# A change to a kernel

A Trainium2 kernel in Tile for eight cores. Each change is traced through the code before it is run; then its result is given, and at the end why.

## The inputs

From the reference program:

~~~python
D_MODEL = 1024
BATCH = 1
SEQ = 512
DEPTH = 2
CHUNK = 64
EPS = 1e-6
NEG_INF = -1e30
N_BRANCH = 3
BR_WIDTH = 512
SGU_BLOCK = 128
SGU_GROUPS = 8
SGU_GROUP_DIM = BR_WIDTH // SGU_GROUPS
MLA_HEADS = 8
MLA_NOPE = 64
MLA_ROPE = 32
MLA_V = 64
MLA_QK = MLA_NOPE + MLA_ROPE
MLA_Q_RANK = 256
MLA_KV_RANK = 128
ROPE_BASE = 10000.0
Q_BLOCK = 128
CA_HEADS = 8
CA_HEAD_DIM = BR_WIDTH // CA_HEADS
LEFT_CHUNKS = 8
BAND = (LEFT_CHUNKS + 1) * CHUNK
REL_CLIP = 128
IN_WIDTHS = (BR_WIDTH, BR_WIDTH, BR_WIDTH,
             MLA_Q_RANK, MLA_KV_RANK, MLA_ROPE, BR_WIDTH,
             BR_WIDTH, BR_WIDTH, BR_WIDTH, BR_WIDTH,
             N_BRANCH * D_MODEL)
D_IN = sum(IN_WIDTHS)
kernel_name = "hybrid_sgu_mla_chunkattn_streaming"
_drawn_inputs = setup_float32
def setup_float32(seed: int = 0) -> dict:
    key = jax.random.key(0)
    ks = jax.random.split(key, 16)
    f32 = jnp.float32
    L, D = DEPTH, D_MODEL
    nrm = lambda k, shape, s: jax.random.normal(k, shape, f32) * s
    return {
        "x": jax.random.normal(ks[0], (BATCH, SEQ, D), f32),
        "w_in": nrm(ks[1], (L, D, D_IN), D ** -0.5),
        "pre_g": 1.0 + nrm(ks[2], (L, D), 0.1),
        "post_g": 1.0 + nrm(ks[3], (L, D), 0.1),
        "sgu_ln_g": 1.0 + nrm(ks[4], (L, BR_WIDTH), 0.1),
        "sgu_ln_b": nrm(ks[5], (L, BR_WIDTH), 0.02),
        "sgu_w": nrm(ks[6], (L, SGU_GROUPS, SGU_BLOCK, SGU_BLOCK), SGU_BLOCK ** -0.5),
        "sgu_b": 1.0 + nrm(ks[7], (L, SGU_GROUPS, SGU_BLOCK), 0.1),
        "mla_q_norm_g": 1.0 + nrm(ks[8], (L, MLA_Q_RANK), 0.1),
        "mla_kv_norm_g": 1.0 + nrm(ks[9], (L, MLA_KV_RANK), 0.1),
        "mla_w_uq": nrm(ks[10], (L, MLA_Q_RANK, MLA_HEADS * MLA_QK), MLA_Q_RANK ** -0.5),
        "mla_w_ukv": nrm(ks[11], (L, MLA_KV_RANK, MLA_HEADS * (MLA_NOPE + MLA_V)), MLA_KV_RANK ** -0.5),
        "ca_rel_bias": nrm(ks[12], (L, CA_HEADS, 2 * REL_CLIP + 1), 0.5),
        "w_branch": nrm(ks[13], (L, N_BRANCH, BR_WIDTH, D), BR_WIDTH ** -0.5),
        "gate_b": nrm(ks[14], (L, N_BRANCH, D), 0.1),
        "w_out": nrm(ks[15], (L, D, D), D ** -0.5),
    }
def setup_float32(seed=0):
    import zlib
    import numpy as np
    out = dict(_drawn_inputs(seed))
    spreads = {}
    factors = {'sgu_ln_b': 4.672, 'mla_q_norm_g': 4.733, 'mla_kv_norm_g': 2.946}
    for name, (base, spread) in spreads.items():
        noise = np.random.default_rng([zlib.crc32(name.encode()), seed]).standard_normal(out[name].shape)
        drawn = base * np.exp(spread * noise) if base else spread * noise
        out[name] = __import__('jax').numpy.asarray(drawn.astype(out[name].dtype))
    for name, factor in factors.items():
        out[name] = (out[name] * factor).astype(out[name].dtype)
    return out
def setup_inputs():
    return {k: jnp.asarray(v).astype(jnp.bfloat16) for k, v in setup_float32(0).items()}
~~~

## The kernel

This version passes the check below.

~~~python
import numpy as np
import concourse.bass as bass
from concourse.replica_groups import CoreAddress, get_dma_mask_from_physical, logical_to_physical_core_id
from concourse import mybir
BF = mybir.dt.bfloat16
F32 = mybir.dt.float32
H16 = mybir.dt.float16
AF = mybir.ActivationFunctionType
ALU = mybir.AluOpType
AX = mybir.AxisListType
W = ("core_a", "core_b", "hbm")
G = [list(range(8))]
EPS = 1e-6
DEPTH = 4
L = 2
OFF = dict(u=0, v=512, za=1024, lat=1536, zb=1952, q=2464, k=2976, vc=3488, zc=4000, g=4512)
def input_shard_spec():
    return {
        "x": (None, W, None),
        "sgu_w": (None, W, None, None),
        "sgu_b": (None, W, None),
        "sgu_ln_g": (None, W),
        "sgu_ln_b": (None, W),
        "mla_w_uq": (None, None, W),
        "mla_w_ukv": (None, None, W),
        "ca_rel_bias": (None, W, None),
    }
def _consts():
    import ml_dtypes
    bf = ml_dtypes.bfloat16
    eye = np.eye(128, dtype=np.float32)
    anti = eye[::-1].copy()
    mask = np.zeros((128, 128), np.float32)
    mask[:64, 64:] = -1e30
    cb = np.concatenate([eye, anti, mask], axis=1).astype(bf)
    i = np.arange(128)
    pair = (i[:, None] % 64 == i[None, :] % 64).astype(np.float32)
    inv = (np.float32(10000.0) ** (-np.arange(16, dtype=np.float32) / np.float32(16))).astype(np.float32)
    ang = (np.arange(512, dtype=np.float32)[:, None] * inv[None, :]).astype(np.float32)
    cos, sin = np.cos(ang), np.sin(ang)
    tok = np.concatenate([cos, cos, -sin, sin], axis=1).astype(np.float32)
    ch = (np.concatenate([cos.T, cos.T, -sin.T, sin.T], axis=0) * 96 ** -0.5).astype(np.float32)
    return cb, pair, tok, ch
def kernel(tc, ins, outs):
    nc = tc.nc
    cb_np, pair_np, tok_np, ch_np = _consts()
    cb_d = nc.inline_tensor(cb_np, name="cst_bf")
    pair_d = nc.inline_tensor(pair_np, name="cst_pair")
    tok_d = nc.inline_tensor(tok_np, name="cst_tok")
    ch_d = nc.inline_tensor(ch_np, name="cst_ch")
    sp = nc.sync
    act = nc.scalar
    dve = nc.vector
    pool_e = nc.gpsimd
    pe = nc.tensor
    pid = nc.sync.partition_id()
    import contextlib
    with contextlib.ExitStack() as st:
        st.enter_context(nc.allow_non_contiguous_dma(reason="small strided parameter loads"))
        P = st.enter_context(tc.sbuf_pool(name="persist", bufs=1))
        Wk = st.enter_context(tc.sbuf_pool(name="work", bufs=2))
        W3 = st.enter_context(tc.sbuf_pool(name="work3", bufs=3))
        W1 = st.enter_context(tc.sbuf_pool(name="work1", bufs=1))
        ps_big = st.enter_context(tc.psum_pool(name="ps_big", bufs=2))
        ps_pv = st.enter_context(tc.psum_pool(name="ps_pv", bufs=1))
        ps_s = st.enter_context(tc.psum_pool(name="ps_s", bufs=2))
        ps_pt = st.enter_context(tc.psum_pool(name="ps_pt", bufs=2))
        ps_o = st.enter_context(tc.psum_pool(name="ps_o", bufs=1))
        st.enter_context(tc.manual_schedule(engines={mybir.EngineType.PE, mybir.EngineType.DVE, mybir.EngineType.Activation, mybir.EngineType.Pool, mybir.EngineType.SP}))
        def T(shape, dt, name):
            return P.tile(shape, dt, name=name)
        def big(name, dt=F32, shape=(128, 512)):
            return ps_big.tile(list(shape), dt, name=name, tag="big")
        wz = T([128, 128], BF, "wz")
        dve.memset(wz[:], 0.0)
        x0 = T([128, 512], BF, "x0")
        cb = T([128, 384], BF, "cb")
        pgr = T([16, 128], BF, "pgr")
        pair = T([128, 128], F32, "pair")
        for h in range(2):
            sp.dma_start(out=x0[h * 64:(h + 1) * 64, :], in_=ins["x"][0, :, h * 512:(h + 1) * 512])
        act.dma_start(out=cb[:], in_=cb_d[:, :])
        act.dma_start(out=pgr[:], in_=ins["pre_g"].rearrange("l (k p) -> (l k) p", p=128))
        act.dma_start(out=pair[:], in_=pair_d[:, :])
        warm_act = T([128, 1], F32, "warm_act")
        act.activation(warm_act[:], wz[:, 0:1], AF.Exp)
        ident, anti, mask = cb[:, 0:128], cb[:, 128:256], cb[:, 256:384]
        ones = T([64, 128], BF, "ones")
        dve.memset(ones[:], 1.0)
        mhalf = T([128, 8], F32, "mhalf")
        dve.memset(mhalf[:], -0.5)
        invn = T([128, 1], F32, "invn")
        dve.memset(invn[0:64, :], 1.0 / 256)
        dve.memset(invn[64:128, :], 1.0 / 128)
        def warm(t, n, cols=512):
            for _ in range(n):
                pe.matmul(t[:, 0:cols], wz[:], wz[:].unsqueeze(1).to_broadcast((128, cols // 128, 128)), start=True, stop=True)
        lat0 = big("lat")
        warm(lat0, 6)
        preg = T([128, L, 8], BF, "preg")
        ident16 = T([128, 128], H16, "ident16")
        w = ins["w_in"]
        wlat, whead, wg, wbr, wout = {}, {}, {}, {}, {}
        par = {}
        chain = []
        hold = []
        def ld(out, in_):
            x = sp.dma_start(out=out, in_=in_)
            while hold:
                tc.add_manual_dep(x.ins, hold.pop().ins.name, mybir.DependencyInfo(mybir.DependencyClass.Sync, mybir.DependencyReason.DATA), reason="weights behind an exchange")
            if len(chain) >= DEPTH:
                tc.add_manual_dep(x.ins, chain[-DEPTH].ins.name, mybir.DependencyInfo(mybir.DependencyClass.Sync, mybir.DependencyReason.DATA), reason="weight queue depth")
            chain.append(x)
            return x
        def load_lat(l):
            wlat[l] = T([128, 8, 416], BF, f"wlat{l}")
            src = w[l, :, OFF["lat"]:OFF["lat"] + 416].rearrange("(k p) c -> p k c", p=128)
            for k in (0, 2, 4, 6):
                ld(wlat[l][:, k:k + 2, :], src[:, k:k + 2, :])
        def load_head(l, names):
            if l not in whead:
                whead[l] = W1.tile([128, 8, 512], BF, name=f"whead{l}", tag=f"whead{l}")
            for nm in names:
                i = ["q", "k", "u", "za", "zb", "zc", "v", "vc"].index(nm)
                ld(whead[l][:, :, i * 64:(i + 1) * 64],
                   w[l, :, bass.ds(pid * 64 + OFF[nm], 64)].rearrange("(k p) c -> p k c", p=128))
        def load_gate(l):
            wg[l] = T([128, 8, 384], BF, f"wg{l}")
            for k in (0, 2, 4, 6):
                ld(wg[l][:, k:k + 2, :], w[l, k * 128:(k + 2) * 128, bass.ds(pid * 384 + OFF["g"], 384)].rearrange("(k p) c -> p k c", p=128))
        def load_br(l, n):
            wbr[l, n] = T([128, 4, 1024], BF, f"wbr{l}_{n}")
            src = ins["w_branch"][l, n].rearrange("(R i1 i0) d -> i1 R i0 d", R=8, i1=4)
            for i1 in range(4):
                ld(wbr[l, n][:, i1, :], src[i1])
        def load_out(l, k0, k1):
            if k0 == 0:
                wout[l] = W1.tile([128, 8, 1024], BF, name="wout")
            for k in range(k0, k1):
                ld(wout[l][:, k, :], ins["w_out"][l, k * 128:(k + 1) * 128, :])
        def sm(name, shape, src, dt=BF):
            t = T(shape, dt, name)
            sp.dma_start(out=t[:], in_=src)
            return t
        load_head(0, ["q", "k"])
        tokcs = T([128, 64], F32, "tokcs")
        sp.dma_start(out=tokcs[64:128, :], in_=tok_d[bass.ds(pid * 64, 64), :])
        scr = nc.dram_tensor("relx", [L, 512], BF)
        rel = ins["ca_rel_bias"]
        sp.dma_start(out=scr[:, 0:257], in_=rel[:, 0, :])
        sp.dma_start(out=scr[:, 257:512].unsqueeze(2), in_=rel[:, 0, 256:257].unsqueeze(2).to_broadcast((L, 255, 1)))
        rc_a = sm("relc", [128, L], rel[:, 0, 256:257].rearrange("l o -> o l").to_broadcast((128, L)))
        qng = sm("qng", [128, L, 2], ins["mla_q_norm_g"].rearrange("l (k p) -> p l k", p=128))
        kvg = sm("kvg", [128, L], ins["mla_kv_norm_g"].rearrange("l p -> p l"))
        H_a = T([128, L, 2, 128], BF, "hank")
        wuq_a = T([128, L, 2, 128], BF, "wuq")
        wukv_a = T([128, L, 128], BF, "wukv")
        ws_a = T([128, L, 128], BF, "ws")
        chcs = T([128, 512], F32, "chcs")
        lnb_a = T([128, L, 64], BF, "lnb")
        sgb_a = T([64, L, 128], BF, "sgb")
        lng_a = T([64, L], BF, "lng")
        gb_a = T([128, L, 3], BF, "gb")
        pg_a = T([128, L, 512], BF, "postg")
        gbf = ins["gate_b"].rearrange("l n d -> l (n d)")
        def load_hank(l):
            sp.dma_start(out=H_a[:, l, :, :], in_=bass.AP(tensor=scr[:, :].tensor, offset=1 + 512 * l, ap=[[1, 128], [128, 2], [1, 128]]))
        def load_up(l):
            sp.dma_start(out=wuq_a[:, l, :, 0:96], in_=ins["mla_w_uq"][l].rearrange("(k p) c -> p k c", p=128))
            sp.dma_start(out=wukv_a[:, l, :], in_=ins["mla_w_ukv"][l])
        def load_ws(l):
            sp.dma_start(out=ws_a[:, l, :], in_=ins["sgu_w"][l, 0])
        def load_post(l):
            for h in range(2):
                sp.dma_start(out=pg_a[h * 64:(h + 1) * 64, l, :], in_=ins["post_g"][l:l + 1, h * 512:(h + 1) * 512].to_broadcast((64, 512)))
        def load_after(l):
            if l == 0:
                load_head(0, ["vc", "v"])
                load_hank(0)
                load_lat(0)
                load_head(0, ["u", "za"])
                load_up(0)
                sp.dma_start(out=chcs[64:128, :], in_=ch_d[:, :])
                load_head(0, ["zb", "zc"])
                load_ws(0)
                sp.dma_start(out=lnb_a[:], in_=ins["sgu_ln_b"][:, :].unsqueeze(0).to_broadcast((128, L, 64)))
                sp.dma_start(out=sgb_a[:], in_=ins["sgu_b"].rearrange("l o t -> o l t").to_broadcast((64, L, 128)))
                sp.dma_start(out=lng_a[:], in_=ins["sgu_ln_g"].rearrange("l c -> c l"))
                for i in range(L):
                    sp.dma_start(out=gb_a[:, i, :], in_=gbf[i, bass.ds(pid * 384, 384)].rearrange("(m p) -> p m", p=128))
                load_gate(0)
                load_br(0, 0)
                load_br(0, 2)
                load_hank(1)
                load_ws(1)
                load_br(0, 1)
                load_post(0)
                load_out(0, 0, 5)
            else:
                load_head(1, ["u", "za"])
                load_up(1)
                load_head(1, ["zb", "zc"])
                load_gate(1)
                load_br(1, 0)
                load_br(1, 2)
                load_post(1)
                load_br(1, 1)
                load_out(1, 0, 8)
        def prep(l):
            d = par[l]
            pt = ps_pt.tile([128, 512], BF, name="pt_ws", tag="pt")
            pe.transpose(pt[:, 0:128], ws_a[:, l], ident)
            wsT = T([128, 128], BF, f"wsT{l}")
            d["wsT"] = wsT
            dve.tensor_copy(wsT[:], pt[:, 0:128])
            pool_e.affine_select(out=wsT[:], in_=wsT[:], pattern=[[1, 128]], compare_op=ALU.is_ge, fill=0.0, base=0, channel_multiplier=-1)
            lngf = T([64, 1], F32, f"lngf{l}")
            pool_e.tensor_copy(lngf[:], lng_a[:, l:l + 1])
            d["lng"] = lngf
        def prep_g(l):
            d = par[l]
            gbh = T([128, 3], F32, f"gbh{l}")
            d["gbh"] = gbh
            pool_e.tensor_scalar(gbh[:], gb_a[:, l], 0.5, None, op0=ALU.mult)
        def prep_up(l):
            d = par[l]
            wuq = wuq_a[:, l]
            pool_e.tensor_copy(wuq[:, :, 96:112], wuq[:, :, 80:96])
            pool_e.tensor_copy(wuq[:, :, 112:128], wuq[:, :, 64:80])
            d["wuq"], d["wukv"] = wuq, wukv_a[:, l]
        def prep2(l):
            d = par[l]
            pw = ps_pt.tile([128, 512], F32, name="pw", tag="pt")
            pe.matmul(pw[0:64, 0:128], lnb_a[:, l], d["wsT"][:], start=True, stop=True)
            B2 = T([64, 128], F32, f"B2{l}")
            dve.tensor_tensor(B2[:], pw[0:64, 0:128], sgb_a[:, l], op=ALU.add)
            d["B2"] = B2
        def prep_lat(l):
            lg = T([128, 4], F32, f"lg{l}")
            dve.memset(lg[:], 1.0)
            dve.tensor_copy(lg[:, 0:1], qng[:, l, 0:1])
            dve.tensor_copy(lg[:, 2:3], qng[:, l, 1:2])
            dve.tensor_copy(lg[:, 1:2], kvg[:, l:l + 1])
            return lg
        def prep_bias(l):
            pb = ps_pt.tile([128, 512], F32, name="pb_rel", tag="pt")
            for i in range(2):
                pe.matmul(pb[:, i * 128:(i + 1) * 128], H_a[:, l, i, :], anti, start=True, stop=True)
            bias = T([128, 512], BF, f"bias{l}")
            rcf = T([128, 1], F32, f"rcf{l}")
            dve.tensor_copy(rcf[:], rc_a[:, l:l + 1])
            dve.memset(bias[:, 0:256], 0.0)
            dve.tensor_scalar(bias[:, 0:256], bias[:, 0:256], rcf[:], None, op0=ALU.add)
            dve.tensor_copy(bias[:, 256:384], pb[:, 128:256])
            dve.tensor_tensor(bias[:, 384:512], pb[:, 0:128], mask, op=ALU.add)
            return bias
        def rms_small(ss_ap, name):
            tot = ps_s.tile([128, 512], F32, name=f"tot_{name}", tag="s")
            pe.matmul(tot[:, 0:1], pair[:], ss_ap, start=True, stop=True)
            a = Wk.tile([128, 1], F32, name="rms_a")
            dve.tensor_scalar(a[:], tot[:, 0:1], 1.0 / 1024, EPS, op0=ALU.mult, op1=ALU.add)
            r = Wk.tile([128, 1], F32, name="rms_r")
            pool_e.tensor_tensor(r[:], a[:], mhalf[:, 0:1], op=ALU.pow)
            return r
        class Fill:
            def __init__(self):
                self.q = []
            def add(self, fn):
                self.q.append(fn)
            def __call__(self, n):
                for _ in range(min(n, len(self.q))):
                    self.q.pop(0)()
        lgs, biases, fins = {}, {}, []
        def layer_body(l, x_h, x_b, lat):
            H = H16
            xr = [W1.tile([128, 8, 4, 64], BF, name=f"xr{h}", tag=f"xr{h}") for h in range(2)]
            xs = W1.tile([128, 8, 512], H, name="xs", tag="xs")
            xrep = T([128, 8, 64], BF, f"xrep{l}")
            latT = T([128, 8, 3, 64], H, f"latT{l}")
            kT = T([128, 512], H, f"kT{l}")
            krr = T([128, 512], H, f"krr{l}")
            vsr = T([128, 8, 8], F32, f"vsr{l}")
            gr = T([128, 8, 3, 64], H, f"gr{l}")
            yr = [T([128, 4, 64], BF, f"yr{l}_{n}") for n in range(3)]
            outs_ = [xr[0][:], xr[1][:], xrep[:], latT[:], krr[64:128, :], vsr[:], gr[:]] + [y[:] for y in yr]
            with tc.collective(replica_groups=G, shared_outs=outs_, sems=11) as cc:
                sems = list(cc.sems)
                def send(pairs, **kw):
                    s = sems.pop(0)
                    m = 0
                    for (dst, src), pat in pairs:
                        m += cc.remote_dma_broadcast_einops(dst, src, remote_sem=s, **pat)
                    return lambda: cc.wait_inc(s, m, acquire=[dst for (dst, _), _ in pairs])
                return layer_in(l, x_h, x_b, lat, send, xr, xs, xrep, latT, kT, krr, vsr, gr, yr)
        def layer_in(l, x_h, x_b, lat, send, xr, xs, xrep, latT, kT, krr, vsr, gr, yr):
            H = H16
            xT = [T([128, 4, 64], BF, f"xT{l}_{h}") for h in range(2)]
            pT = ps_pt.tile([128, 4, 128], BF, name="pT_x", tag="pt")
            for j in range(4):
                pe.transpose(pT[:, j, :], x_b[:, j * 128:(j + 1) * 128], ident)
            ss = Wk.tile([128, 1], F32, name="ss")
            junk = W1.tile([128, 512], BF, name="junk")
            act.activation(junk[:], x_b[:], AF.Square, accum_out=ss[:])
            if l == 0:
                pg_ps = ps_s.tile([128, 512], F32, name="pg_ps", tag="s")
                pe.matmul(pg_ps[:, 0:16], pgr[:], ident[0:16, 0:16], start=True, stop=True)
                dve.tensor_copy(preg[:].rearrange("p l k -> p (l k)"), pg_ps[:, 0:16])
            def cols(h):
                dve.tensor_tensor(xT[h][:], pT[:, :, h * 64:(h + 1) * 64],
                                  preg[:, l, h * 4:(h + 1) * 4].unsqueeze(2).to_broadcast((128, 4, 64)), op=ALU.mult)
            cols(0)
            w0 = send([((xr[0][:], xT[0][:]), dict(repeat="R p k t -> S p R k t"))])
            r = rms_small(ss[:], f"x{l}")
            cols(1)
            warm(lat, 4)
            if l == 0:
                dve.tensor_copy(ident16[:], ident)
            dgr = Wk.tile([64, 64], BF, name="dgr")
            dve.tensor_scalar(dgr[:], ident[0:64, 0:64], r[0:64], None, op0=ALU.mult)
            if l > 0:
                x_h = x_h()
            prp = ps_s.tile([128, 512], F32, name="prp", tag="s")
            pe.matmul(prp[:, 0:64], ones[:], dgr[:], start=True, stop=True)
            rown = T([128, 64], BF, f"rown{l}")
            hold.append(act.copy(rown[:], prp[:, 0:64]))
            load_after(l)
            xn = W1.tile([128, 512], H, name="xn")
            dve.tensor_scalar(xn[:], x_h[:], r[:], None, op0=ALU.mult)
            w2 = send([((xrep[:], rown[:]), dict(repeat="R p t -> S p R t"))])
            w1 = send([((xr[1][:], xT[1][:]), dict(repeat="R p k t -> S p R k t"))])
            w0()
            w2()
            w1()
            warm(lat, 1)
            xTn = T([128, 8, 64], H, f"xTn{l}")
            pTn = ps_pt.tile([128, 4, 128], H, name="pT_xn", tag="pt")
            for j in range(4):
                pe.transpose(pTn[:, j, :], xn[:, j * 128:(j + 1) * 128], ident16[:])
            for h in range(2):
                dve.tensor_tensor(xTn[:, h * 4:(h + 1) * 4, :], pTn[:, :, h * 64:(h + 1) * 64],
                                  preg[:, l, h * 4:(h + 1) * 4].unsqueeze(2).to_broadcast((128, 4, 64)), op=ALU.mult)
            def scale(k):
                dve.tensor_tensor(xs[:, k, :].rearrange("p (R t) -> p R t", R=8), xr[k // 4][:, :, k % 4, :], xrep[:], op=ALU.mult)
            lc = {}
            def lat_mm():
                for k in range(8):
                    pe.matmul(lat[0:64, 0:256], xTn[:, k, :], wlat[l][:, k, 0:256], start=(k == 0), stop=(k == 7))
                    pe.matmul(lat[64:128, 0:160], xTn[:, k, :], wlat[l][:, k, 256:416], start=(k == 0), stop=(k == 7))
            def lat_1():
                ssl = Wk.tile([128, 1], F32, name="ssl")
                act.activation(junk[0:64, 0:256], lat[0:64, 0:256], AF.Square, accum_out=ssl[0:64])
                act.activation(junk[64:128, 0:128], lat[64:128, 0:128], AF.Square, accum_out=ssl[64:128])
                latn = lc["n"] = T([128, 256], H, f"latn{l}")
                dve.memset(latn[64:128, 192:256], 0.0)
                t1 = Wk.tile([128, 32], F32, name="t1")
                t2 = Wk.tile([128, 32], F32, name="t2")
                dve.tensor_tensor(t1[64:128, :], lat[64:128, 128:160], tokcs[64:128, 0:32], op=ALU.mult)
                dve.tensor_tensor(t2[64:128, 0:16], lat[64:128, 144:160], tokcs[64:128, 32:48], op=ALU.mult)
                dve.tensor_tensor(t2[64:128, 16:32], lat[64:128, 128:144], tokcs[64:128, 48:64], op=ALU.mult)
                for e in range(2):
                    dve.tensor_tensor(latn[64:128, 128 + 32 * e:160 + 32 * e], t1[64:128, :], t2[64:128, :], op=ALU.add)
                al = Wk.tile([128, 1], F32, name="al")
                dve.tensor_scalar(al[:], ssl[:], invn[:], EPS, op0=ALU.mult, op1=ALU.add)
                rl = lc["r"] = Wk.tile([128, 1], F32, name="rl")
                pool_e.tensor_tensor(rl[:], al[:], mhalf[:, 0:1], op=ALU.pow)
            def lat_2():
                latn, rl = lc["n"], lc["r"]
                dve.tensor_scalar(latn[0:64, :], lat[0:64, 0:256], rl[0:64], None, op0=ALU.mult)
                dve.tensor_scalar(latn[64:128, 0:128], lat[64:128, 0:128], rl[64:128], None, op0=ALU.mult)
            def lat_3():
                lt = T([128, 4, 64], H, f"lt{l}")
                pL = ps_pt.tile([128, 4, 64], H, name="pL", tag="pt")
                for j in range(2):
                    pe.transpose(pL[:, 2 * j:2 * j + 2, :], lc["n"][:, j * 128:(j + 1) * 128], ident16[:])
                dve.tensor_tensor(lt[:], pL[:], lgs[l][:].unsqueeze(2).to_broadcast((128, 4, 64)), op=ALU.mult)
                wl = send([((latT[:], lt[:, 0:3, :]), dict(repeat="R p j t -> S p R j t")),
                           ((krr[64:128, :], lt[0:64, 3, :]), dict(repeat="R p t -> S p (R t)"))])
                wl()
            if l > 0:
                lat_mm()
            pqk = big("pqk")
            warm(pqk, 3)
            for k in range(4):
                scale(k)
            if l > 0:
                lat_1()
            for k in range(4, 8):
                scale(k)
            if l > 0:
                lat_2()
            if l == L - 1:
                fin = W1.tile([128, 8, 512], BF, name="fin", tag="whead0")
                pool_e.memset(fin[:].rearrange("p a b -> p (a b)").bitcast(F32), 0.0)
                fins.append(fin)
            for k in range(8):
                pe.matmul(pqk[:], whead[l][:, k, 0:128], xs[:, k, :], start=(k == 0), stop=(k == 7))
            if l == 0:
                lgs[0] = prep_lat(0)
                biases[0] = prep_bias(0)
            qT = W1.tile([64, 512], H, name="qTc")
            kTc = W1.tile([64, 512], H, name="kTc")
            act.mul(qT[:], pqk[0:64, :], 0.125)
            act.copy(kTc[:], pqk[64:128, :])
            pv = ps_pv.tile([128, 4, 128], F32, name="pv", tag="pv")
            for b in range(4):
                if b == 1 and l > 0:
                    lat_3()
                for k in range(8):
                    pe.matmul(pv[:, b, :], xs[:, k, b * 128:(b + 1) * 128], whead[l][:, k, 384:512], start=(k == 0), stop=(k == 7))
            vc = W1.tile([128, 4, 64], H, name="vc")
            act.copy(vc[:], pv[:, :, 64:128])
            vsb = W1.tile([128, 4, 64], F32, name="vsb")
            act.copy(vsb[:], pv[:, :, 0:64])
            fill = Fill()
            late = []
            def group(name, wt, c0, done, last=False):
                t = {}
                def one(k):
                    if k == 0:
                        t["t"] = big(name)
                    pe.matmul(t["t"][:], wt[:, k, c0:c0 + 128], xs[:, k, :], start=(k == 0), stop=(k == 7))
                    if k == 7:
                        late.append(lambda: done(t["t"])) if last else done(t["t"])
                for k in range(8):
                    fill.add(lambda k=k: one(k))
            th = W1.tile([128, 512], H, name="th", tag="th")
            sza = W1.tile([64, 512], BF, name="sza")
            us = W1.tile([64, 512], BF, name="us")
            def done_uz(t):
                act.activation(th[64:128, :], t[64:128, :], AF.Tanh, scale=0.5)
                dve.scalar_tensor_tensor(sza[:], th[64:128, :], 1.0, t[64:128, :], op0=ALU.add, op1=ALU.mult)
                dve.scalar_tensor_tensor(us[:], t[0:64, :], 0.25, sza[:], op0=ALU.mult, op1=ALU.mult)
            th2 = W1.tile([128, 512], H, name="th2", tag="th2")
            sz = W1.tile([128, 512], BF, name="sz")
            def done_zz(t):
                act.activation(th2[:], t[:], AF.Tanh, scale=0.5)
                dve.scalar_tensor_tensor(sz[:], th2[:], 1.0, t[:], op0=ALU.add, op1=ALU.mult)
            gt = T([128, 3, 512], H, f"gt{l}")
            def done_g(m):
                def f(t):
                    act.activation(gt[:, m, :], t[:], AF.Tanh, scale=0.5, bias=d["gbh"][:, m:m + 1])
                    send([((gr[:, :, m, :], gt[:, m, :]), dict(rearrange="R p (S t) -> S p R t"))])()
                return f
            group("puz", whead[l], 128, done_uz)
            group("pzz", whead[l], 256, done_zz)
            for m in range(3):
                group("pg", wg[l], m * 128, done_g(m), m == 2)
            ctx = {}
            blk = [0, 1, 2, 3, 3, 2, 1, 0]
            def S(i):
                b = blk[i]
                n = (b + 1) * 128
                s = ps_s.tile([128, 512], F32, name="s", tag="s")
                q_, k_, kd = (qT, kTc, 64) if i < 4 else (ctx["qTm"], kT, 128)
                pe.matmul(s[:, 0:n], q_[0:kd, b * 128:(b + 1) * 128], k_[0:kd, 0:n], start=True, stop=False)
                if i < 4:
                    pe.matmul(s[:, 0:n], ident, biases[l][:, (3 - b) * 128:512], start=False, stop=True)
                else:
                    pe.matmul(s[:, b * 128:n], ident, mask, start=False, stop=True)
                nm = Wk.tile([128, 1], F32, name="nm")
                dve.tensor_reduce(nm[:], s[:, 0:n], axis=AX.X, op=ALU.max, negate=True)
                p = W3.tile([128, 512], H, name="p")
                rs = W3.tile([128, 1], F32, name="rs")
                act.activation(p[:, 0:n], s[:, 0:n], AF.Exp, bias=nm[:], scale=1.0, accum_out=rs[:])
                ctx[i] = [p, rs]
            def D(i):
                p, rs = ctx[i]
                rr = Wk.tile([128, 1], F32, name="rr")
                dve.reciprocal(rr[:], rs[:])
                dg = W3.tile([128, 128], H, name="dg")
                dve.tensor_scalar(dg[:], ident, rr[:], None, op0=ALU.mult)
                ctx[i].append(dg)
            def PT(i):
                b = blk[i]
                n = (b + 1) * 128
                p, rs, dg = ctx[i]
                pt = ps_pt.tile([128, 512], F32, name="pt", tag="pt")
                for j in range(b + 1):
                    pe.matmul(pt[:, j * 128:(j + 1) * 128], p[:, j * 128:(j + 1) * 128], dg[:], start=True, stop=True)
                pT = Wk.tile([128, 512], H, name="pT")
                act.copy(pT[:, 0:n], pt[:, 0:n])
                ctx[i] = pT
            def PV(i):
                b = blk[i]
                if i % 4 == 0:
                    ctx["o"] = ps_o.tile([64, 512], F32, name="o", tag="o")
                o, pT = ctx["o"], ctx[i]
                V = vc if i < 4 else ctx["vm"]
                for j in range(b + 1):
                    pe.matmul(o[:, b * 128:(b + 1) * 128], V[:, j, :], pT[:, j * 128:(j + 1) * 128], start=(j == 0), stop=(j == b))
            def up_q():
                pq = ps_pv.tile([128, 512], F32, name="pq", tag="pv")
                for k, slot in ((0, 0), (1, 2)):
                    pe.matmul(pq[:], d["wuq"][:, k, :], latT[:, :, slot, :], start=(k == 0), stop=(k == 1))
                pk = ps_o.tile([64, 512], F32, name="pk", tag="o")
                pe.matmul(pk[:], d["wukv"][:, 0:64], latT[:, :, 1, :], start=True, stop=True)
                ctx["up"] = pq, pk
            def up_q2():
                pq, pk = ctx["up"]
                qTm = ctx["qTm"] = W1.tile([128, 512], H, name="qTm")
                act.mul(qTm[0:64, :], pq[0:64, :], 96 ** -0.5)
                act.copy(kT[0:64, :], pk[:])
                dve.tensor_tensor(qTm[64:128, :], pq[64:128, :], chcs[64:128, :], op=ALU.mult)
                pool_e.tensor_copy(kT[64:128, :], krr[64:128, :])
            def up_v():
                pvm = ps_pv.tile([128, 4, 128], F32, name="pvm", tag="pv")
                for b in range(4):
                    for e in range(2):
                        pe.matmul(pvm[e * 64:(e + 1) * 64, b, 0:64], latT[:, 2 * b + e, 1, :], d["wukv"][:, 64:128], start=True, stop=True)
                vm = ctx["vm"] = W1.tile([128, 4, 64], H, name="vm")
                act.copy(vm[:], pvm[:, :, 0:64])
            def send_y(n, y):
                send([((yr[n][:], y[:]), dict(rearrange="R (i1 i0) (S t) -> S (R i0) i1 t", sizes=dict(i1=4)))])()
            def stats():
                vst = T([128, 8], F32, f"vst{l}")
                vsq = W1.tile([128, 4, 64], F32, name="vsq", tag="vsq")
                act.activation(vsq[:], vsb[:], AF.Square)
                dve.reduce_sum(vst[:, 0:4], vsb[:], axis=AX.X)
                dve.reduce_sum(vst[:, 4:8], vsq[:], axis=AX.X)
                send([((vsr[:], vst[:]), dict(repeat="R p c -> S p R c"))])()
            def sgu1():
                vs = Wk.tile([128, 8], F32, name="vs")
                dve.reduce_sum(vs[:], vsr[:].rearrange("p R c -> p c R"), axis=AX.X)
                mv = Wk.tile([128, 8], F32, name="mv")
                pool_e.tensor_scalar(mv[:], vs[:], 1.0 / 512, None, op0=ALU.mult)
                m2 = Wk.tile([128, 4], F32, name="m2")
                pool_e.tensor_tensor(m2[:], mv[:, 0:4], mv[:, 0:4], op=ALU.mult)
                va = Wk.tile([128, 4], F32, name="va")
                pool_e.tensor_tensor(va[:], mv[:, 4:8], m2[:], op=ALU.subtract)
                pool_e.tensor_scalar(va[:], va[:], 0.0, EPS, op0=ALU.max, op1=ALU.add)
                vr = Wk.tile([128, 4], F32, name="vr")
                pool_e.tensor_tensor(vr[:], va[:], mhalf[:, 0:4], op=ALU.pow)
                vx = W1.tile([128, 4, 64], F32, name="vx", tag="vsq")
                pool_e.tensor_tensor(vx[:], vsb[:], mv[:, 0:4].unsqueeze(2).to_broadcast((128, 4, 64)), op=ALU.subtract)
                vh = ctx["vh"] = W1.tile([128, 4, 64], BF, name="vh")
                pool_e.tensor_tensor(vh[:], vx[:], vr[:].unsqueeze(2).to_broadcast((128, 4, 64)), op=ALU.mult)
            def sgu3():
                vh = ctx["vh"]
                pm = ps_pv.tile([128, 4, 128], F32, name="pm", tag="pv")
                for b in range(4):
                    pe.matmul(pm[0:64, b, :], vh[:, b, :], d["wsT"][:], start=True, stop=True)
                ya1 = W1.tile([64, 4, 128], BF, name="ya1", tag="ya1")
                dve.scalar_tensor_tensor(ya1[:], pm[0:64], d["lng"][:], d["B2"][:].unsqueeze(1).to_broadcast((64, 4, 128)), op0=ALU.mult, op1=ALU.add)
                y_a = T([64, 512], BF, f"y_a{l}")
                dve.tensor_tensor(y_a[:], ya1[:].rearrange("p b t -> p (b t)"), us[:], op=ALU.mult)
                send_y(0, y_a)
            def y_attn(n, half):
                y = T([64, 512], BF, f"y{n}_{l}")
                x = dve.scalar_tensor_tensor(y[:], ctx["o"][:], 0.25, sz[half * 64:(half + 1) * 64, :], op0=ALU.mult, op1=ALU.mult)
                send_y(n, y)
                if n == 1 and l + 1 < L:
                    hold.append(x)
            pbs = {}
            def branch(n):
                def one(dt):
                    if dt == 0:
                        pbs[n] = big("pb", shape=(128, 8, 64))
                    for i1 in range(4):
                        pe.matmul(pbs[n][:, dt, :], wbr[l, n][:, i1, dt * 128:(dt + 1) * 128], yr[n][:, i1, :], start=(i1 == 0), stop=(i1 == 3))
                for dt in range(8):
                    fill.add(lambda dt=dt: one(dt))
            branch(0)
            branch(2)
            for i in range(8):
                S(i)
                if i == 7:
                    y_attn(2, 1)
                if i == 0:
                    if l == 0:
                        par[0] = {"postg": pg_a[:, 0]}
                    d = par[l]
                    if l == 0:
                        lat_mm()
                        lat_1()
                    else:
                        stats()
                else:
                    D(i - 1)
                if i == 1:
                    if l == 0:
                        stats()
                    prep_up(l)
                if i == 3:
                    up_q()
                    up_q2()
                    sgu1()
                fill(3)
                if i == 0 and l == 0:
                    lat_2()
                if i == 1 and l == 0:
                    lat_3()
                if i >= 2:
                    PT(i - 2)
                if i == 2:
                    prep_g(l)
                if i == 4:
                    up_v()
                    if l == 0:
                        prep(0)
                fill(2)
                if i >= 3:
                    PV(i - 3)
                if i == 5:
                    if l == 0:
                        prep2(0)
                    sgu3()
            D(7)
            PT(6)
            PT(7)
            late.pop()()
            PV(5)
            fill(4)
            PV(6)
            fill(1)
            PV(7)
            y_attn(1, 0)
            if l + 1 < L:
                load_out(l, 5, 8)
                load_lat(l + 1)
                load_head(l + 1, ["q", "k", "vc", "v"])
                par[l + 1] = {"postg": pg_a[:, l + 1]}
                lgs[l + 1] = prep_lat(l + 1)
                prep(l + 1)
                biases[l + 1] = prep_bias(l + 1)
            fill(100)
            if l + 1 < L:
                prep2(l + 1)
            grf = gr[:].rearrange("p R m t -> p (R m t)")
            mn = {}
            for n in (0, 2):
                mn[n] = W1.tile([128, 512], BF, name=f"mn{n}", tag="th2" if n == 0 else "th")
                dve.scalar_tensor_tensor(mn[n][:], grf[:, n * 512:(n + 1) * 512], 1.0, pbs[n][:].rearrange("p a b -> p (a b)"), op0=ALU.add, op1=ALU.mult)
            m01 = W1.tile([128, 512], BF, name="m01", tag="ya1")
            dve.tensor_tensor(m01[:], mn[0][:], mn[2][:], op=ALU.add)
            po = ps_pv.tile([128, 512], F32, name="po", tag="pv")
            warm(po, 4)
            mT = []
            pb1 = [ps_s.tile([128, 4, 64], F32, name="pb1", tag="s") for _ in range(2)]
            for h in range(2):
                for dt in range(4):
                    for i1 in range(4):
                        c = (4 * h + dt) * 128
                        pe.matmul(pb1[h][:, dt, :], wbr[l, 1][:, i1, c:c + 128], yr[1][:, i1, :], start=(i1 == 0), stop=(i1 == 3))
            for h in range(2):
                c = slice(h * 256, (h + 1) * 256)
                mn1 = W1.tile([128, 256], BF, name=f"mn1{h}")
                dve.scalar_tensor_tensor(mn1[:], grf[:, 512 + h * 256:512 + (h + 1) * 256], 1.0, pb1[h][:].rearrange("p a b -> p (a b)"), op0=ALU.add, op1=ALU.mult)
                m = T([128, 4, 64], BF, f"mT{l}_{h}")
                dve.tensor_tensor(m[:].rearrange("p a b -> p (a b)"), m01[:, c], mn1[:], op=ALU.add)
                mT.append(m)
            for k in range(8):
                for h in range(2):
                    pe.matmul(po[h * 64:(h + 1) * 64, :], mT[k // 4][:, k % 4, :], wout[l][:, k, h * 512:(h + 1) * 512], start=(k == 0), stop=(k == 7))
            lat = big("lat") if l + 1 < L else None
            junk2 = W1.tile([128, 512], BF, name="junk")
            so = Wk.tile([128, 1], F32, name="so")
            act.activation(junk2[:], po[:], AF.Square, accum_out=so[:])
            tg = W1.tile([128, 512], F32, name="tg")
            dve.tensor_tensor(tg[:, 0:256], po[:, 0:256], d["postg"][:, 0:256], op=ALU.mult)
            if lat is not None:
                warm(lat, 2)
            r = rms_small(so[:], f"o{l}")
            dve.tensor_tensor(tg[:, 256:512], po[:, 256:512], d["postg"][:, 256:512], op=ALU.mult)
            if lat is not None:
                warm(lat, 5)
            xb = T([128, 512], BF, f"xb{l}")
            dve.scalar_tensor_tensor(xb[:], tg[:], r[:], x_h[:], op0=ALU.mult, op1=ALU.add)
            if l + 1 == L:
                return None, xb, lat
            def make_xf():
                xf = W1.tile([128, 512], F32, name="xf")
                dve.scalar_tensor_tensor(xf[:], tg[:], r[:], x_h[:], op0=ALU.mult, op1=ALU.add)
                return xf
            return make_xf, xb, lat
        xc, xb, lat = x0, x0, lat0
        for l in range(L):
            xc, xb, lat = layer_body(l, xc, xb, lat)
        fin = fins[0]
        with tc.collective(replica_groups=G, shared_outs=[fin[:]], sems=1) as cc:
            (s,) = cc.sems
            for arm in tc.SwitchCoreId([mybir.EngineType.Pool], n=512):
                rank = arm.logical % 8
                base = arm.logical - rank
                phys = [logical_to_physical_core_id(base + q, arm.node_id_4) for q in range(8)]
                to = CoreAddress.from_physical(phys[0])
                masks = [get_dma_mask_from_physical(p, phys[0]) for p in phys]
                cc.remote_dma(fin[:, rank, :], xb[:], remote_sem=s, pid=to.pnc, routing_id=arm.pa.rid, dma_engine_mask=masks[rank])
                if rank == 0:
                    cc.wait_inc(s, sum(bin(m).count("1") for m in masks), acquire=[fin[:]])
        for h in range(2):
            (sp if h == 0 else act).dma_start(
                out=outs[0][0].rearrange("(R t) c -> t R c", R=8)[:, :, h * 512:(h + 1) * 512],
                in_=fin[h * 64:(h + 1) * 64])
~~~

## The check

Each version is built for the chip and then run in the instruction-level simulator with its race detector on. The run must end, and the outputs must be finite and agree with the reference within bounds. A version can fail by a data race, a semaphore race, a deadlock, NaN or inf, wrong values, a read of memory that it has not written, or a refusal by the build. The simulator fills memory that was never written with NaN and refuses most reads of bytes that still belong to an earlier tile. Tile gives a tile its slot at its first write; tiles of one tag take their slots in the order in which the code first writes them, while other ready work may be reordered; a deadlock over slots is found when the kernel is built.

## Change 1, to the kernel above

~~~diff
--- before.py
+++ after.py
@@ -195,7 +195,7 @@
                 load_ws(1)
                 load_br(0, 1)
                 load_post(0)
-                load_out(0, 0, 5)
+                load_out(0, 0, 6)
             else:
                 load_head(1, ["u", "za"])
                 load_up(1)
@@ -305,13 +305,14 @@
                 pg_ps = ps_s.tile([128, 512], F32, name="pg_ps", tag="s")
                 pe.matmul(pg_ps[:, 0:16], pgr[:], ident[0:16, 0:16], start=True, stop=True)
                 dve.tensor_copy(preg[:].rearrange("p l k -> p (l k)"), pg_ps[:, 0:16])
-            def cols(h):
-                dve.tensor_tensor(xT[h][:], pT[:, :, h * 64:(h + 1) * 64],
-                                  preg[:, l, h * 4:(h + 1) * 4].unsqueeze(2).to_broadcast((128, 4, 64)), op=ALU.mult)
-            cols(0)
-            w0 = send([((xr[0][:], xT[0][:]), dict(repeat="R p k t -> S p R k t"))])
+            def cols(g):
+                dve.tensor_tensor(xT[g][:].rearrange("p (h j) t -> p j h t", h=2),
+                                  pT[:, 2 * g:2 * g + 2, :].rearrange("p j (h t) -> p j h t", h=2),
+                                  preg[:, l, :].rearrange("p (h j) -> p j h", h=2)[:, 2 * g:2 * g + 2].unsqueeze(3).to_broadcast((128, 2, 2, 64)), op=ALU.mult)
+                return send([((xr[g][:], xT[g][:]), dict(repeat="R p k t -> S p R k t"))])
+            w0 = cols(0)
+            w1 = cols(1)
             r = rms_small(ss[:], f"x{l}")
-            cols(1)
             warm(lat, 4)
             if l == 0:
                 dve.tensor_copy(ident16[:], ident)
@@ -327,10 +328,9 @@
             xn = W1.tile([128, 512], H, name="xn")
             dve.tensor_scalar(xn[:], x_h[:], r[:], None, op0=ALU.mult)
             w2 = send([((xrep[:], rown[:]), dict(repeat="R p t -> S p R t"))])
-            w1 = send([((xr[1][:], xT[1][:]), dict(repeat="R p k t -> S p R k t"))])
             w0()
+            w1()
             w2()
-            w1()
             warm(lat, 1)
             xTn = T([128, 8, 64], H, f"xTn{l}")
             pTn = ps_pt.tile([128, 4, 128], H, name="pT_xn", tag="pt")
@@ -339,8 +339,11 @@
             for h in range(2):
                 dve.tensor_tensor(xTn[:, h * 4:(h + 1) * 4, :], pTn[:, :, h * 64:(h + 1) * 64],
                                   preg[:, l, h * 4:(h + 1) * 4].unsqueeze(2).to_broadcast((128, 4, 64)), op=ALU.mult)
-            def scale(k):
-                dve.tensor_tensor(xs[:, k, :].rearrange("p (R t) -> p R t", R=8), xr[k // 4][:, :, k % 4, :], xrep[:], op=ALU.mult)
+            KS = (0, 1, 4, 5, 2, 3, 6, 7)
+            def raw(k):
+                return xr[(k % 4) // 2][:, :, (k // 4) * 2 + k % 2, :]
+            def scale(k, eng=dve):
+                eng.tensor_tensor(xs[:, k, :].rearrange("p (R t) -> p R t", R=8), raw(k), xrep[:], op=ALU.mult)
             lc = {}
             def lat_mm():
                 for k in range(8):
@@ -376,41 +379,38 @@
                 wl = send([((latT[:], lt[:, 0:3, :]), dict(repeat="R p j t -> S p R j t")),
                            ((krr[64:128, :], lt[0:64, 3, :]), dict(repeat="R p t -> S p (R t)"))])
                 wl()
-            if l > 0:
-                lat_mm()
             pqk = big("pqk")
-            warm(pqk, 3)
-            for k in range(4):
+            for i, k in enumerate(KS):
+                if i == 4 and l > 0:
+                    lat_mm()
+                pe.matmul(pqk[:], whead[l][:, k, 0:128], raw(k), start=(i == 0), stop=(i == 7))
+            xrf = xrep[:].rearrange("p R t -> p (R t)")
+            rc = ps_s.tile([128, 512], F32, name="rc", tag="s")
+            for b in range(4):
+                pe.matmul(rc[:, b:b + 1], xrf[0:1, b * 128:(b + 1) * 128], ones[0:1, 0:1], start=True, stop=True)
+            pv = ps_pv.tile([128, 4, 128], F32, name="pv", tag="pv")
+            for b in range(4):
+                for i, k in enumerate(KS):
+                    pe.matmul(pv[:, b, :], raw(k)[:, 2 * b:2 * b + 2, :], whead[l][:, k, 384:512], start=(i == 0), stop=(i == 7))
+            for k in KS[6:]:
+                scale(k, pool_e)
+            for k in KS[:2]:
                 scale(k)
-            if l > 0:
-                lat_1()
-            for k in range(4, 8):
+            qT = W1.tile([64, 512], H, name="qTc")
+            kTc = W1.tile([64, 512], H, name="kTc")
+            dve.scalar_tensor_tensor(qT[:], pqk[0:64, :], 0.125, xrf[0:64, :], op0=ALU.mult, op1=ALU.mult)
+            dve.tensor_tensor(kTc[:], pqk[64:128, :], xrf[64:128, :], op=ALU.mult)
+            rcs = Wk.tile([128, 4], F32, name="rcs")
+            dve.tensor_copy(rcs[:], rc[:, 0:4])
+            for k in KS[2:6]:
                 scale(k)
-            if l > 0:
-                lat_2()
-            if l == L - 1:
-                fin = W1.tile([128, 8, 512], BF, name="fin", tag="whead0")
-                pool_e.memset(fin[:].rearrange("p a b -> p (a b)").bitcast(F32), 0.0)
-                fins.append(fin)
-            for k in range(8):
-                pe.matmul(pqk[:], whead[l][:, k, 0:128], xs[:, k, :], start=(k == 0), stop=(k == 7))
             if l == 0:
                 lgs[0] = prep_lat(0)
                 biases[0] = prep_bias(0)
-            qT = W1.tile([64, 512], H, name="qTc")
-            kTc = W1.tile([64, 512], H, name="kTc")
-            act.mul(qT[:], pqk[0:64, :], 0.125)
-            act.copy(kTc[:], pqk[64:128, :])
-            pv = ps_pv.tile([128, 4, 128], F32, name="pv", tag="pv")
-            for b in range(4):
-                if b == 1 and l > 0:
-                    lat_3()
-                for k in range(8):
-                    pe.matmul(pv[:, b, :], xs[:, k, b * 128:(b + 1) * 128], whead[l][:, k, 384:512], start=(k == 0), stop=(k == 7))
             vc = W1.tile([128, 4, 64], H, name="vc")
-            act.copy(vc[:], pv[:, :, 64:128])
+            dve.tensor_tensor(vc[:], pv[:, :, 64:128], rcs[:].unsqueeze(2).to_broadcast((128, 4, 64)), op=ALU.mult)
             vsb = W1.tile([128, 4, 64], F32, name="vsb")
-            act.copy(vsb[:], pv[:, :, 0:64])
+            dve.tensor_tensor(vsb[:], pv[:, :, 0:64], rcs[:].unsqueeze(2).to_broadcast((128, 4, 64)), op=ALU.mult)
             fill = Fill()
             late = []
             def group(name, wt, c0, done, last=False):
@@ -568,27 +568,31 @@
                 if i == 0:
                     if l == 0:
                         par[0] = {"postg": pg_a[:, 0]}
+                        lat_mm()
                     d = par[l]
-                    if l == 0:
-                        lat_mm()
-                        lat_1()
-                    else:
-                        stats()
+                    lat_1()
                 else:
                     D(i - 1)
                 if i == 1:
-                    if l == 0:
-                        stats()
+                    fill(2)
+                    lat_3()
+                    stats()
                     prep_up(l)
+                    if l == L - 1:
+                        fin = W1.tile([128, 2, 8, 256], BF, name="fin", tag="whead0")
+                        pool_e.memset(fin[:].rearrange("p a b c -> p (a b c)").bitcast(F32), 0.0)
+                        fins.append(fin)
+                    fill(1)
+                elif i != 3:
+                    fill(3)
+                if i == 0:
+                    lat_2()
+                if i == 3:
+                    fill(3)
                 if i == 3:
                     up_q()
                     up_q2()
                     sgu1()
-                fill(3)
-                if i == 0 and l == 0:
-                    lat_2()
-                if i == 1 and l == 0:
-                    lat_3()
                 if i >= 2:
                     PT(i - 2)
                 if i == 2:
@@ -615,7 +619,7 @@
             PV(7)
             y_attn(1, 0)
             if l + 1 < L:
-                load_out(l, 5, 8)
+                load_out(l, 6, 8)
                 load_lat(l + 1)
                 load_head(l + 1, ["q", "k", "vc", "v"])
                 par[l + 1] = {"postg": pg_a[:, l + 1]}
@@ -664,7 +668,9 @@
             if lat is not None:
                 warm(lat, 5)
             xb = T([128, 512], BF, f"xb{l}")
-            dve.scalar_tensor_tensor(xb[:], tg[:], r[:], x_h[:], op0=ALU.mult, op1=ALU.add)
+            for h in range(2):
+                c = slice(h * 256, (h + 1) * 256)
+                dve.scalar_tensor_tensor(xb[:, c], tg[:, c], r[:], x_h[:, c], op0=ALU.mult, op1=ALU.add)
             if l + 1 == L:
                 return None, xb, lat
             def make_xf():
@@ -676,18 +682,22 @@
         for l in range(L):
             xc, xb, lat = layer_body(l, xc, xb, lat)
         fin = fins[0]
-        with tc.collective(replica_groups=G, shared_outs=[fin[:]], sems=1) as cc:
-            (s,) = cc.sems
+        ov = outs[0][0].rearrange("(R t) c -> t R c", R=8)
+        for h in range(2):
+            sp.dma_start(out=ov[:, 0, h * 512:(h + 1) * 512], in_=xb[h * 64:(h + 1) * 64])
+        with tc.collective(replica_groups=G, shared_outs=[fin[:]], sems=2) as cc:
+            sems = list(cc.sems)
             for arm in tc.SwitchCoreId([mybir.EngineType.Pool], n=512):
                 rank = arm.logical % 8
                 base = arm.logical - rank
                 phys = [logical_to_physical_core_id(base + q, arm.node_id_4) for q in range(8)]
                 to = CoreAddress.from_physical(phys[0])
                 masks = [get_dma_mask_from_physical(p, phys[0]) for p in phys]
-                cc.remote_dma(fin[:, rank, :], xb[:], remote_sem=s, pid=to.pnc, routing_id=arm.pa.rid, dma_engine_mask=masks[rank])
-                if rank == 0:
-                    cc.wait_inc(s, sum(bin(m).count("1") for m in masks), acquire=[fin[:]])
-        for h in range(2):
-            (sp if h == 0 else act).dma_start(
-                out=outs[0][0].rearrange("(R t) c -> t R c", R=8)[:, :, h * 512:(h + 1) * 512],
-                in_=fin[h * 64:(h + 1) * 64])
+                for h in range(2):
+                    if rank:
+                        cc.remote_dma(fin[:, h, rank, :], xb[:, h * 256:(h + 1) * 256], remote_sem=sems[h], pid=to.pnc, routing_id=arm.pa.rid, dma_engine_mask=masks[rank])
+                    else:
+                        cc.wait_inc(sems[h], sum(bin(m).count("1") for m in masks[1:]), acquire=[fin[:, h]])
+        for c in range(2):
+            for h in range(2):
+                sp.dma_start(out=ov[:, 1:8, h * 512 + c * 256:h * 512 + (c + 1) * 256], in_=fin[h * 64:(h + 1) * 64, c, 1:8, :])
~~~

### Trace

1. Hunks in order.
   - `load_out(0, 0, 6)` pairs with `load_out(l, 6, 8)`: split of the `wout` loads.
   - `cols(g)`: new feature order in `xT[g]`; both x sends now precede the rms; waits run w0, w1, w2.
   - `KS`, `raw(k)`, `scale(k, eng)`: index into `xr`, write `xs`, partly on Pool.
   - `pqk` and `pv` matmuls take `raw(k)`; new PSUM tile `rc` (tag "s"), new `rcs`; `qT`, `kTc`, `vc`, `vsb` are scaled on DVE.
   - Loop: `lat_1`, `lat_2`, `lat_3`, `stats` get one place for both layers; `fin` is reshaped and moved; fills are regrouped.
   - `xb` is written in halves.
   - Tail: rank 0 stores `xb` directly; the gather uses two semaphores and skips rank 0.

2. `wout`: `k0 == 0` allocates in the first call, k=0..5; the second writes k=6,7. Together 0..7, before `po` reads them. `ld` still pops `hold`, so the dependency on `y_attn(1, 0)` lands on the first ld of the second call. Covered.

3. Layout of `xT`. Transposing block j of `x_b` puts x[t, h*512+j*128+p] at `pT[p, j, h*64+t]`, so the feature block is k = 4h+j. For g=0 the input view is j in {0,1}, h in {0,1}, 64 tokens; the gain view "p (h j) -> p j h" gives index 4h+j; the output "p (h j) t -> p j h t" puts it at slot 2h+(j-2g). All three are [128,2,2,64].
   `raw(k)`: k=0 gives xr[0] slot 0; k=3 gives xr[1] slot 1; k=5 gives xr[0] slot 3; k=7 gives xr[1] slot 3. The mapping agrees with 2h+j%2, so the right features meet `whead[l][:, k, ...]`. Three free dims per operand fit the three-dimensional tensor-tensor layout, and only `pT` is in PSUM.

4. Do the moved sends upset the semaphores? `sems.pop(0)` runs in code order, the same on all cores, and the sends, counted by kind, are x0, x1, xrep, lat, vsr, three g, three y = 11, matching `sems=11`. Each send has its own semaphore and its count m. The second send needs only `cols(1)`, which DVE runs before the rms, so no ring forms with `rown`.

5. New readers of `xr` and `xrep`: PE, Pool and DVE. Each wait names them in `acquire=[dst ...]`, and `w0()`, `w1()`, `w2()` all precede the first `raw(k)` read. For the next layer the same tags `xr0`, `xr1` take new tiles, listed in `shared_outs`. PE's reads in layer 0 are tracked accesses like DVE's, and finish long before layer 1. How the collective sends its ready signal is not printed, but it concerns the same tiles as before.

6. `pqk`: moving operand [128,8,64] into [128,512], the form that `latT[:, :, slot, :]` into `pq` already has. `start` at i=0 (k=0), `stop` at i=7 (k=7), all eight k once. In layer 1 `lat_mm` interleaves, but `lat` is another tile of tag "big", hence another bank; its first_mm cannot clear `pqk`'s bits.

7. `pv`: stationary `raw(k)[:, 2b:2b+2, :]` is [128,2,64], steps 256 and 1, 128 columns. Is a two-dimensional stationary pattern legal? It starts from dim 0 for partitions and stays in the row of 4*64*8 elements. The Trainium skill describes an operand as a start address with several step/count pairs, dim 0 giving the partitions and later dims element steps; it states no one-step rule for an ordinary stationary operand. It gives fast weight load a column-step range, but nothing on whether two runs lower that way. The older `up_v` splits the same kind of operand in two matmuls, so no printed line shows this form built. A residue of doubt stays here.
   Tokens: b=1 reads R=2,3, that is tokens 128..255, as the old `xs` slice did.

8. `rc`: K=1, out column b = xrep row 0, tokens b*128..b*128+127, times 1.0. Every partition of `rown` holds r[t], because `ones` times the diagonal `dgr` copies it to all rows. So `rc[p, b]` is r of token b*128+p, which is `pv[p, b, :]`'s token. Four `start=True` in one bank: the clear touches bits and not data, so columns 0..2 survive the later starts. All of the columns 0:4 read by `rcs` are written.

9. Scaling operands: `qT` takes one PSUM input and `xrf[0:64]`; `kTc` takes `pqk[64:128]` and `xrf[64:128]`; `vc`, `vsb` take PSUM and `rcs`. Each has at most one PSUM tensor input and one SBUF input. Arithmetic: (W·x·g)·r equals W·(x·g·r), and 0.125 is kept. Pool's `scale` of k=6,7 touches only SBUF: `xr`, `xrep`, `xs`. DVE covers 0,1 then 4,5,2,3, so all eight slices of `xs` exist before the first fill.

10. PSUM slots. Tag "s" in order: pg_ps, tot, prp, rc, S tiles; `rc` is freed by the `rcs` copy, which DVE reaches after `qT` and `kTc`, whose matmuls precede on PE. `S(0)` follows. Tag "big": lat, pqk, then puz at the first `fill(3)`. Could puz wait on lat? Its last reader `lat_2` is later in the code, yet DVE reaches it without needing any fill, as `lat_2` wants only lat and Pool's `rl`. Layer 0 had this order already, and `pqk`'s slot is free besides. Tag "pv": one slot, freed by `vc` and `vsb` before `pq` at i=3. Tag "pt": pL at i=1 before the first `PT` at i=2. No ring.

11. Loop counts: i=0: 3+2=5; i=1: 2+1+2, total 10; i=2: 15; i=3: 20, as before. The 8th closes puz at i=1, the 16th pzz at i=3. `done_g` first runs at item 24, i=4, after `prep_g` at i=2. `lat_3` (i=1) follows `lat_2` (i=0); `up_q` (i=3) reads `latT` after `wl()`. `sgu1` at i=3 follows `stats` at i=1. Order holds for both layers.

12. `fin`: 2*8*256*2 = 8192 bytes, equal to whead0's 8*512*2. At layer 1, whead0's last reads lie in layer 0. The memset covers all of it, so non-zero ranks read zeros and rank 0's unused row 0 is not read. New SBUF is just `rcs`, tens of bytes.

13. Tail. Ranks 1..7 send `xb[:, h*256:...]` to `fin[:, h, rank, :]` with `sems[h]`; rank 0 waits for `masks[1:]` on each, so the sum drops exactly its own share. Output block c,h: columns h*512+c*256, shape [64,7,256] on both sides, and `acquire=[fin[:, h]]` covers each read. Row R=0 comes from rank 0's `xb`. Other ranks now store their own `xb` in R=0 of their own outputs where zeros stood; the code gathers only to `phys[0]`, so their outputs were never complete. How outputs are compared is not printed.

14. Weighing: layout, semaphore counts, slots and fill order all close. Riskiest new access is the two-run stationary operand of `pv`; shape [128,2,64] against a 128-row output and the multi-pair operand form support it. The smaller doubt is the store by other ranks. The forecast is that the kernel passes.

Verdict before the run: it passes the check (chance of passing: 80 in 100).

### Result

The version was refused by the build.

~~~text
AssertionError: matmul: the stationary operand (lhsT) lowers to [[2048, 128], [256, 2], [1, 64]], which must be a [K, M] pattern with exactly one free dimension (got 3 dims including the partition dim); slice or rearrange lhsT so its free dims merge (the compiler back end: "RHS AP can only have one free dimension")
~~~

## Trying a fix

Step 7 raised this fault as a doubt. The refused pattern is `raw(k)[:, 2 * b:2 * b + 2, :]`: 2048 is the row of `xr`, `[256, 2]` the two `R`, `[1, 64]` the tokens. One matmul per `R`, as in `up_v`, keeps `xr`'s layout; `rc`'s `xrf` slice has one run.

~~~diff
--- before.py
+++ after.py
@@ -392,5 +392,6 @@
             for b in range(4):
                 for i, k in enumerate(KS):
-                    pe.matmul(pv[:, b, :], raw(k)[:, 2 * b:2 * b + 2, :], whead[l][:, k, 384:512], start=(i == 0), stop=(i == 7))
+                    for e in range(2):
+                        pe.matmul(pv[e * 64:(e + 1) * 64, b, :], raw(k)[:, 2 * b + e, :], whead[l][:, k, 384:512], start=(i == 0), stop=(i == 7))
             for k in KS[6:]:
                 scale(k, pool_e)
~~~

Each stationary operand is now [128, 64] with one free run, and its output is 64 partitions starting at 0 or 64. The two interleaved groups lie in different quadrants, as in `lat_mm`, so neither start clears the other's bits, and block b ends before b+1 starts. Tokens and the 4 blocks of `pv` stay complete, with no new memory. The remaining risk is a later fault hidden by the refusal, in the reordered loop or the two-semaphore tail. Chance of passing: 82 in 100.

The patched version was refused by the build.

~~~text
ValueError: After the barrier signal I-1631 (kernel.py:689), a core can reach the end of the program without waiting for the barrier (by arm 4 of any switch_core_id). On that path, issue one of the tc.collective's transfers or signals, or call its wait_entry_barrier.
~~~

### A second try, on top of the first

The first fault is gone: the build gets past the `pv` matmuls and refuses the tail, a fault the first one hid. The message names barrier signal I-1631 at line 689, likely the last `tc.collective`, and arm 4 of a switch. Change 1 put `cc.remote_dma` under `if rank:`. Ranks 1 to 7 issue two transfers each; an arm of rank 0 has only two `cc.wait_inc`, which announce counts and execute nothing. That core signals the barrier and never waits for it; arm 4 is likely such an arm. A repair must give rank 0 a transfer or a barrier wait. `wait_entry_barrier` needs an argument `synchronizes` whose values are not printed, so rank 0 sends again, as before the change, and each sum counts all of `masks`. Only this skip is undone; the halves, two semaphores and direct store stay.

~~~diff
--- before.py
+++ after.py
@@ -696,8 +696,7 @@
                 masks = [get_dma_mask_from_physical(p, phys[0]) for p in phys]
                 for h in range(2):
-                    if rank:
-                        cc.remote_dma(fin[:, h, rank, :], xb[:, h * 256:(h + 1) * 256], remote_sem=sems[h], pid=to.pnc, routing_id=arm.pa.rid, dma_engine_mask=masks[rank])
-                    else:
-                        cc.wait_inc(sems[h], sum(bin(m).count("1") for m in masks[1:]), acquire=[fin[:, h]])
+                    cc.remote_dma(fin[:, h, rank, :], xb[:, h * 256:(h + 1) * 256], remote_sem=sems[h], pid=to.pnc, routing_id=arm.pa.rid, dma_engine_mask=masks[rank])
+                    if rank == 0:
+                        cc.wait_inc(sems[h], sum(bin(m).count("1") for m in masks), acquire=[fin[:, h]])
         for c in range(2):
             for h in range(2):
~~~

Every arm now issues two transfers, so each core waits for the barrier it signals, in the form the passing kernel had. On each semaphore eight senders add their mask's bits and rank 0 announces the same sum. Rank 0's own block lands in `fin[:, h, 0, :]`, which is allocated and which the final stores skip; the direct store and the sends only read `xb`. What remains is a fault in the run that the refusals have hidden so far. Chance of passing: 85 in 100.

The patched version passed the check.

The run confirms both repairs together: the patched version passed, though not run on a chip. Together the two patches cure both build faults. Besides the barrier wait, rank 0's final stores again wait for its own copy into `fin[:, h, 0, :]`, since the announced sum counts it, as in the kernel before the change. The skip of that copy is given up, although the final stores do not read it, and `pv` now takes two matmuls where one stood. That `wait_entry_barrier` "needs an argument `synchronizes`" rests on no printed line; the message gives only the method's name.

## Why change 1 failed

Two rules decide the case, and both come from the build's messages. The stationary operand of a matmul must, unless `perf_mode` is DoubleRow, have exactly one free dimension after merging. Before the change `pv` read `xs[:, k, b * 128:(b + 1) * 128]`, which is one run already. The same `raw(k)` as the moving operand of `pqk` is accepted.

The second rule showed once the first fault was mended: a core that signals a collective's barrier must wait for it on its path to the end of the program, by whichever arm of a `switch_core_id` it goes. A transfer or signal of that collective, or its `wait_entry_barrier`, brings the wait; a declared count does not. Before the change `cc.remote_dma` stood outside any test of the rank, so every arm had a transfer.

On a chip. The build refuses this version, so no program exists and nothing reaches a chip.

The trace in hindsight. Step 7 went wrong. It asked "Is a two-dimensional stationary pattern legal?", found the steps 256 and 1, and rested on "it states no one-step rule for an ordinary stationary operand", which does not make the pattern legal; it left only "a residue of doubt". Step 14 then counted "the multi-pair operand form" as support, although that describes the general encoding and does not say that every operand role accepts it.

The printed code held a strong hint that step 7 cited and did not follow: `up_v` loops `for e in range(2)` and writes two 64-row halves from `latT[:, 2 * b + e, 1, :]`, splitting just such a strided pair. The patched version uses that form.

Step 13 treated the tail as a matter of counts and `acquire`. Its count was right, but it did not ask what makes rank 0 wait for the barrier once that rank no longer calls `cc.remote_dma`. The second message showed that nothing does.

To carry over. When a change makes a matmul's stationary operand a slice across an outer dimension, write out its step and count pairs and check that the free dimensions merge into one; a pattern accepted as a moving operand does not show that it is accepted as lhsT. When a change takes one rank's transfers out of a collective, check that this rank still waits for the collective's barrier.
